# A change to a kernel

A Trainium2 kernel in raw Bass. Each change is traced through the code before it is run; then its result is given, and at the end why.

## The inputs

From the reference program:

~~~python
D_MODEL = 1024
BATCH = 1
SEQ = 128
DEPTH = 1
DEC_BATCH = 1
DEC_SEQ = 1024
PAST_LEN = 256
GRID_W = 64
W_A = 256
W_B = 256
W_C = 512
HEAD_C = 64
H_C = W_C // HEAD_C
D_MIX = W_A + W_B + W_C
CONV_A = 3
CONV_B = 31
LORA_W = 64
LORA_A = 64
N_DIR = 2
OFF_B = 4 * W_A
OFF_C = OFF_B + 3 * W_B
SHIFT_W = 3 * W_C + N_DIR * LORA_W + N_DIR * LORA_A
OFF_G = OFF_C + SHIFT_W
D_IN = OFF_G + W_C
RMS_EPS = 1e-6
LN_EPS = 1e-5
GN_EPS = 64e-5
kernel_name = "hybrid_conv_rwkv7_flow_step"
_drawn_inputs = setup_inputs
def setup_inputs(seed: int = 0) -> dict:
    key = jax.random.key(seed)
    ks = jax.random.split(key, 32)
    nrm = lambda i, shape, s: jax.random.normal(ks[i], shape, jnp.float32) * s
    L = DEPTH
    return {
        'x_prompt': nrm(0, (BATCH, SEQ, D_MODEL), 1.0),
        'x_sample': nrm(1, (DEC_BATCH, DEC_SEQ, D_MODEL), 1.0),
        'c': nrm(2, (DEC_BATCH, D_MODEL), 1.0),
        'state_rwkv': nrm(3, (DEC_BATCH, DEPTH, N_DIR, H_C, HEAD_C, HEAD_C), 0.3),
        'c_ctx': nrm(4, (D_MODEL,), 1.0),
        'ada_w': nrm(5, (L, D_MODEL, 3 * D_MODEL), 0.5 * D_MODEL ** -0.5),
        'ada_b': nrm(6, (L, 3 * D_MODEL), 0.02),
        'g_pre': 1.0 + nrm(7, (L, D_MODEL), 0.05),
        'g_post': 1.0 + nrm(8, (L, D_MODEL), 0.05),
        'w_in': nrm(9, (L, D_MODEL, D_IN), D_MODEL ** -0.5),
        'conv_a': nrm(10, (L, CONV_A, W_A), CONV_A ** -0.5),
        'conv_b': nrm(11, (L, CONV_B, W_B), CONV_B ** -0.5),
        'conv_b_bias': nrm(12, (L, W_B), 0.02),
        'ln_b_g': 1.0 + nrm(13, (L, W_B), 0.05),
        'ln_b_b': nrm(14, (L, W_B), 0.02),
        'mu': jax.random.uniform(ks[15], (L, SHIFT_W), jnp.float32, 0.1, 0.9),
        'w0': jax.random.uniform(ks[16], (L, N_DIR, W_C), jnp.float32, -4.0, 1.0),
        'w2': nrm(17, (L, N_DIR, LORA_W, W_C), 0.1 * LORA_W ** -0.5),
        'a0': nrm(18, (L, N_DIR, W_C), 0.5),
        'a2': nrm(19, (L, N_DIR, LORA_A, W_C), 0.1 * LORA_A ** -0.5),
        'k_k': 0.85 + nrm(20, (L, W_C), 0.05),
        'k_a': 1.0 + nrm(21, (L, W_C), 0.05),
        'r_k': nrm(22, (L, H_C, HEAD_C), 0.1),
        'gn_g': 1.0 + nrm(23, (L, W_C), 0.05),
        'gn_b': nrm(24, (L, W_C), 0.02),
        'w_out': nrm(25, (L, D_MIX, D_MODEL), D_MIX ** -0.5),
    }
def setup_inputs(seed=0):
    import zlib
    import numpy as np
    out = dict(_drawn_inputs(seed))
    spreads = {}
    factors = {'state_rwkv': 7.734,
     'g_post': 3.986,
     'conv_b_bias': 8.0,
     'ln_b_g': 8.0,
     'ln_b_b': 49.869,
     'w2': 4.072,
     'gn_g': 5.306,
     'gn_b': 24.182}
    for name, (base, spread) in spreads.items():
        noise = np.random.default_rng([zlib.crc32(name.encode()), seed]).standard_normal(out[name].shape)
        drawn = base * np.exp(spread * noise) if base else spread * noise
        out[name] = __import__('jax').numpy.asarray(drawn.astype(out[name].dtype))
    for name, factor in factors.items():
        out[name] = (out[name] * factor).astype(out[name].dtype)
    return out
~~~

## The kernel

This version passes the check below. Parts that the changes do not touch are left out, as marked.

~~~python
from contextlib import ExitStack
import concourse.bass as bass
from concourse import mybir
ALU = mybir.AluOpType
ACT = mybir.ActivationFunctionType
F32 = mybir.dt.float32
F32R = mybir.dt.float32r
P = 128
D_MODEL = 1024
KT = D_MODEL // P
SEQ, DEC_SEQ = 128, 1024
GRID_W = 64
# ... lines 13 to 20 left out
C = 64
PAIRS = 4
# ... lines 23 to 61 left out
def hybrid_step_kernel(nc, x_prompt, x_sample, c, state_rwkv, c_ctx, ada_w, ada_b, g_pre, g_post, w_in,
# ... lines 63 to 65 left out
    with ctx:
# ... lines 67 to 107 left out
        eyes = sb("eyes", C)
# ... lines 109 to 134 left out
        DIRS = range(2)
# ... lines 136 to 256 left out
        with nc.Block() as block:
            @block.sync
            def _(sp):
# ... lines 260 to 276 left out
                for g, tiles in enumerate(GROUPS[1:]):
# ... lines 278 to 299 left out
                for n, (kind, k) in enumerate(LOADS):
# ... lines 301 to 328 left out
            def _(pool):
# ... lines 330 to 348 left out
                for half in range(2):
                    r = slice(64 * half, 64 * half + 64)
                    link(pool.tensor_copy(eyes[r, :], blocks[r, 0, r]))
# ... lines 352 to 354 left out
                for n, (sign, base) in enumerate(((1, -1), (1, 0), (-1, -1), (-1, 0))):
                    link(pool.affine_select(out=triw[:, n, :], in_=triw[:, n, :], compare_op=ALU.is_ge, fill=0.0,
                                            base=base, pattern=[[sign, P]], channel_multiplier=-sign))
                for d in range(2):
                    for half in range(2):
                        r = slice(64 * half, 64 * half + 64)
                        for slot, kind in enumerate((0, 1, 0)):
                            link(pool.tensor_copy(tri[r, d, slot, :], triw[r, 2 * d + kind, r]))
                for n, e in enumerate((RMS_EPS, LN_EPS, KK_EPS, GN_EPS)):
# ... lines 364 to 394 left out
            def _(act):
# ... lines 396 to 401 left out
                def evict(i):
                    for half in range(2):
                        act.wait_ge(s_xt, 2 * i + half + 1)
                        act.activation(xT_half(i, half), xbank(i, half).rearrange("p (k t) -> p k t", k=4),
                                       ACT.Copy).then_inc(s_xc[0], 1)
                for g, tiles in enumerate(GROUPS):
# ... lines 408 to 418 left out
                def round_weights(p):
# ... lines 420 to 422 left out
                    act.activation(w_round[:, p % 2, :], ring[:, slot_of("z", p), :], ACT.Copy).then_inc(s_wh, 1)
                act.wait_ge(s_const, 2)
                round_weights(0)
                for at, (n, k) in enumerate(H_CUTS):
# ... lines 427 to 431 left out
                    act.activation(hi_of_h[:, k, lo:hi], lo_full[k][:, lo:hi], ACT.Copy).then_inc(s_ha, 1)
# ... lines 433 to 458 left out
                for j, kind in enumerate(TILES):
# ... lines 460 to 469 left out
                    elif kind == "xa":
                        act.activation(as3(xa[:, h, :]), z, ACT.Copy).then_inc(s_xa, 1)
                    elif kind == "ga":
                        act.activation(as3(xa[:, 2 + h, :]), z, ACT.Tanh, scale=0.5).then_inc(s_th, 1)
                    elif kind == "mix":
# ... lines 475 to 482 left out
                        act.activation(as3(dest(i)), z, ACT.Copy, scale=omu[:, i:i + 1])
                        act.activation(as3(raw[:, i % 2, :]), z, ACT.Copy).then_inc(s_raw, 1)
# ... lines 485 to 607 left out
            def _(dve):
# ... lines 609 to 631 left out
                for g, tiles in enumerate(GROUPS):
# ... lines 633 to 695 left out
                def conv_taps(g, first, last):
                    x, o = T[:, 2 + g, :], T[:, 4 + g, :]
                    order = [CONV_B // 2] + [t for t in range(CONV_B) if t != CONV_B // 2]
                    for t in order[first:last]:
# ... lines 700 to 704 left out
                        for at, n, step in ((TP, SEQ, 1), (TS, ROWS, GRID_W)):
# ... lines 706 to 709 left out
                            done = dve.scalar_tensor_tensor(out=o[:, a:b], in0=x[:, a + off * step:b + off * step], scalar=w,
                                                            in1=o[:, a:b], op0=ALU.mult, op1=ALU.add)
                        if t == order[-1]:
                            done.then_inc(s_cv, 1)
                        else:
                            link(done)
# ... lines 716 to 759 left out
                for j, kind in enumerate(TILES):
# ... lines 761 to 818 left out
        q_si = sem2("state_transposed")
        q_s0 = sem2("first_state_copied")
        q_fs = sem2("final_state_transposed")
        q_fc = sem2("final_state_copied")
        q_ns = sem2("new_state_stored")
# ... lines 824 to 847 left out
        q_kv = sem2("keys_by_token")
# ... lines 849 to 857 left out
        q_rhs = sem2("rhs_multiplied")
        q_rh = sem2("rhs_copied")
        q_U = sem2("u_multiplied")
        q_uc = sem2("u_copied")
        q_ya = sem2("outputs_begun")
        q_yb = sem2("outputs_ended")
        q_ye = sem2("outputs_added")
        q_state = sem2("state_multiplied")
        q_sa = sem2("state_added")
        q_st = sem2("state_ready")
        assert sems2 == list(range(sems2[0], sems2[0] + len(sems2)))
        lo, hi = slice(0, 64), slice(64, 128)
        HALVES = (lo, hi)
        OTHER = (hi, lo)
        G = C + 2
        take = carve()
        xw = take(2, PAIRS, G)
        av = take(2, PAIRS, C)
        LS = take(3, PAIRS, G)
        kd = take(2, PAIRS, C)
        bt = take(PAIRS, C)
        dend = take(2, 2, PAIRS)
        BK = take(2, PAIRS, 2, C)
        QK = [take(2, PAIRS, 2, C) for _ in range(2)]
        GM = [take(2, 2 * PAIRS, 2, C) for _ in range(2)]
        KBT = [take(2, 2 * PAIRS, C) for _ in range(2)]
        UV = [take(2, 2 * PAIRS, C) for _ in range(2)]
        UT = take(2 * PAIRS, C)
        Um = [take(2 * PAIRS, C) for _ in range(3)]
        X = [take(2 * PAIRS, C) for _ in range(2)]
        Y = [take(2 * PAIRS, C) for _ in range(2)]
        PX = take(2 * PAIRS, C)
        RH = take(2 * PAIRS, C)
        S = [take(2, PAIRS, C) for _ in range(2)]
        LA = LS[:, 0:3:2]
        eN = xw[:, :, :, 1:1 + C]
        eA = LA[:, :, :, 1:1 + C]
        eB = (LS[:, 0, :, 0:C], LS[:, 2, :, 2:G])
        WO_AT = 4 * W
        WO_PAST = WO_AT + 16 * D_MODEL - 18 * W + 4
        wo = zflat[:, WO_AT:WO_AT + 8 * D_MODEL].rearrange("p (k n) -> p k n", k=8)
        wo_hi = rounded("w_out_rounded", zc_at + 4 * (WO_AT + 8 * D_MODEL), 8, D_MODEL)
        wo_lo = rounded("w_out_rest", zc_at + 4 * WO_AT, 8, D_MODEL)
        WO_PARTS = 4
        WO_ORDER = (0, 1, 2, 3)
        REST_OF_WO_BY = (0, 0, 1, 1)
        s_wo = [sem(f"w_out_landed_{c}") for c in range(WO_PARTS)]
        f_wh = sem("w_out_rounded")
        f_wr = [sem("w_out_rest_by_pool"), sem("w_out_rest_by_dve")]
        def wo_part(c):
            return slice(2 * WO_ORDER[c], 2 * WO_ORDER[c] + 2)
        def rest_of_w_out(e, c):
            part = wo_part(c)
            e.wait_ge(f_wh, c + 1)
            e.tensor_tensor(wo_lo[:, part, :], wo[:, part, :], wo_hi[:, part, :].bitcast(F32),
                            ALU.subtract).then_inc(f_wr[REST_OF_WO_BY[c]], 1)
        PC, SC = SEQ // C, DEC_SEQ // C
        N = PC + SC
        STARTS = [(TP + C * i, TP + C * (PC - 1 - i)) for i in range(PC)] + \
                 [(TS + C * i, TS + C * (SC - 1 - i)) for i in range(SC)]
        def first(n, d):
            return STARTS[n][d] not in [at for pair in STARTS[:n] for at in pair]
        def chunk(tiles, n, d):
            return tiles[:, :, STARTS[n][d]:STARTS[n][d] + C]
        def bank(b):
            return ps[:, b, :].rearrange("p (h c) -> p h c", c=C)
        def by_channel(b):
            return ps[:, b, :].rearrange("p (d a c) -> p d a c", d=2, a=PAIRS)
        def head(d, g, a):
            return PAIRS * (g ^ d) + a
        def flat(t):
            return t.rearrange("p d a c -> p (d a) c")
        def earlier(e, s, value):
            if value > 0:
                e.wait_ge(s, value)
        HEADS = [(a, g) for a in range(PAIRS) for g in range(2)]
        state_out = new_state[0, 0].rearrange("d (a g) v k -> d g v a k", g=2)
        with nc.Block() as block:
            @block.sync
            def _(sp):
# ... lines 938 to 948 stand in the diff
                for c in range(WO_PARTS):
# ... lines 950 to 955 stand in the diff
                    earlier(pe, q_kv, 2 * n)
                    for which, (w, src) in enumerate(((w2s, lwT), (a2s, laT))):
                        for a in range(PAIRS):
                            for d, r in enumerate(HALVES):
                                at = C * (PAIRS * which + a)
                                last = pe.matmul(ps[:, 4 + d, at:at + C], w[r, P * a:P * a + P],
                                                 src[r, STARTS[n][d]:STARTS[n][d] + C], start=True, stop=True)
                    last.then_inc(q_lora, 1)
                def transpose_v(n):
                    earlier(pe, q_m[1], 2 * n)
                    for d in DIRS:
                        for a, g in HEADS:
                            last = pe.matmul(ps[OTHER[d], 6 + (g ^ d), C * a:C * a + C], chunk(vT, n, d)[HALVES[g], a, :],
                                             eyes[HALVES[g], :], start=True, stop=True)
                    last.then_inc(q_vt, 1)
                def gram(n, d):
                    pe.wait_ge(q_bN, 2 * (n + 1))
                    pe.wait_ge(q_kN, 2 * (n + 1))
                    pe.wait_ge(q_q, 2 * (n + 1))
                    if d == 0:
                        pe.wait_ge(q_x, 4 * (n + 1))
                    else:
                        pe.wait_ge(q_v, 2 * (n + 1))
                    for a, g in HEADS:
                        r = HALVES[g]
                        last = pe.matmul(ps[:, 4 + 2 * d + g, P * a:P * a + P], BK[r, d, a, :, :], QK[n % 2][r, d, a, :, :],
                                         start=True, stop=True)
                        if a == PAIRS - 1:
                            last.then_inc(q_g[d], 1)
                def transpose_keys(n):
                    pe.wait_ge(q_m[0], 2 * (n + 1))
                    for d in DIRS:
                        for a, g in HEADS:
                            at = C * (PAIRS * d + a)
                            last = pe.transpose(ps[:, 4 + g, at:at + C], BK[HALVES[g], d, a, :, :].rearrange("p s c -> p (s c)"),
                                                eyes[HALVES[g], :])
                    last.then_inc(q_kt, 1)
                def product(n, l):
                    pe.wait_ge(q_um[l], n + 1)
                    pe.wait_ge(q_X, 5 * n + l)
                    earlier(pe, q_F, 5 * n + l - 1)
                    for h in range(2 * PAIRS):
                        for r in HALVES:
                            last = pe.matmul(bank(0)[r, h, :], Um[l % 3][r, h, :], X[n % 2][r, h, :], start=True, stop=True)
                    last.then_inc(q_P, 1)
                def update(n, l):
                    pe.wait_ge(q_F, 5 * n + l)
                    earlier(pe, q_Y, 5 * n + l - 1)
                    if l == 1:
                        pe.wait_ge(q_Y0, n + 1)
                    for h in range(2 * PAIRS):
                        for r in HALVES:
                            last = pe.matmul(bank(1)[r, h, :], PX[r, h, :], Y[n % 2][r, h, :], start=True, stop=True)
# ... lines 1009 to 1014 stand in the diff
                    pe.wait_ge(q_v, 2 * (n + 1))
                    pe.wait_ge(q_m[0], 2 * (n + 1))
                    pe.wait_ge(q_m[1], 2 * (n + 1))
                    for cross in range(2):
                        for a in range(PAIRS):
                            for d in DIRS:
                                g = d ^ cross
                                pe.matmul(ps[HALVES[d], 2 + cross, C * a:C * a + C], QK[n % 2][HALVES[g], d, a, 0, :],
                                          state[HALVES[g], d, a, :], start=(a == 0), stop=False, skip_group_check=True)
                    rhs_keys(n, 1).then_inc(q_r1, 1)
                def rhs_end(n):
                    pe.wait_ge(q_r1, n + 1)
                    rhs_keys(n, 0).then_inc(q_rhs, 1)
                def rhs_keys(n, cross):
                    for a in range(PAIRS):
                        for d in DIRS:
                            h = PAIRS * cross + a
                            last = pe.matmul(ps[HALVES[d], 2 + cross, C * a:C * a + C], GM[n % 2][OTHER[d], d, h, 0, :],
                                             UV[n % 2][OTHER[d], d, h, :], start=False, stop=(a == PAIRS - 1),
                                             skip_group_check=True)
                    return last
                def solve(n):
                    pe.wait_ge(q_rh, n + 1)
                    pe.wait_ge(q_Y, 5 * (n + 1))
                    for h in range(2 * PAIRS):
                        for r in HALVES:
                            last = pe.matmul(bank(2)[r, h, :], Y[n % 2][r, h, :], RH[r, h, :], start=True, stop=True)
                    last.then_inc(q_U, 1)
                def outputs_begin(n):
                    state = S[min(n // PC, 1)]
                    pe.wait_ge(q_rh, n + 1)
                    for d in DIRS:
                        for a, g in HEADS:
                            r = HALVES[g]
                            last = pe.matmul(by_channel(3)[r, d, a, :], state[r, d, a, :], QK[n % 2][r, d, a, 1, :],
                                             start=((d, a) == (0, 0)), stop=False, skip_group_check=True)
                    last.then_inc(q_ya, 1)
                def outputs_end(n):
                    pe.wait_ge(q_uc, 2 * (n + 1))
                    for d in DIRS:
                        for a, g in HEADS:
                            h = head(d, g, a)
                            last = pe.matmul(by_channel(3)[HALVES[g], d, a, :], UV[n % 2][:, d, h, :], GM[n % 2][:, d, h, 1, :],
                                             start=False, stop=((d, a) == (1, PAIRS - 1)), skip_group_check=True)
                    last.then_inc(q_yb, 1)
                def new_state_part(n):
                    if n == N - 1:
                        return
                    pe.wait_ge(q_uc, 2 * (n + 1))
                    pe.wait_ge(q_kv, 2 * (n + 1))
                    for d in DIRS:
                        for a, g in HEADS:
                            h = head(d, g, a)
# ... lines 1068 to 1090 stand in the diff
                        product(n2, 2)
                    if 0 <= n3 < N:
                        new_state_part(n3)
                    if 0 <= n2 < N:
                        update(n2, 2)
                    if 0 <= n3 < N:
                        outputs_end(n3)
                    if 0 <= n2 < N:
                        product(n2, 3)
                    if 0 <= n1 < N:
                        gram(n1, 0)
                    if 0 <= n2 < N:
                        update(n2, 3)
# ... lines 1104 to 1109 stand in the diff
                        transpose_v(n0)
                    if 0 <= n2 < N:
# ... lines 1112 to 1117 stand in the diff
                        update(n2, 5)
                        rhs_end(n2)
                    if 0 <= n1 < N:
                        product(n1, 1)
                    if 0 <= n2 < N:
# ... lines 1123 to 1130 stand in the diff
            def _(act):
                def decay_tanh(n):
                    act.wait_ge(q_x, 4 * (n + 1))
                    act.activation(eN, eN, ACT.Tanh, scale=0.5).then_inc(q_tw, 1)
                def decay_shift(n):
                    act.wait_ge(q_tw, n + 1)
                    act.activation(eN, eN, ACT.Copy, bias=1.0).then_inc(q_p1, 1)
                def rate_tanh(n):
                    act.wait_ge(q_x, 4 * (n + 1))
                    act.activation(av, av, ACT.Tanh, scale=0.5).then_inc(q_ta, 1)
                def key_factor(n):
                    act.wait_ge(q_ta, n + 1)
                    earlier(act, q_kN, 2 * n)
                    earlier(act, q_bt, 2 * n)
                    for a in range(PAIRS):
                        act.activation(kd[:, :, a, :], av[:, :, a, :], ACT.Identity, bias=oka[:, a:a + 1],
                                       scale=hka[:, a:a + 1]).then_inc(q_f, 1)
                def rate(n):
                    act.wait_ge(q_f, 4 * (n + 1))
                    act.activation(av, av, ACT.Copy, bias=0.5, scale=0.5).then_inc(q_a, 1)
                def inverse_decay(n):
                    act.wait_ge(q_log, n + 1)
                    act.activation(eN, eA, ACT.Exp, scale=E_HALF / 2).then_inc(q_eN, 1)
                def decay(n):
                    act.wait_ge(q_eN, n + 1)
                    act.activation(LA, LA, ACT.Exp, scale=-E_HALF / 2).then_inc(q_eA, 1)
                def chunk_decay(n):
                    act.wait_ge(q_eA, n + 1)
                    earlier(act, q_st, n - 1)
                    for d, end in enumerate((C, 1)):
                        act.activation(dend[:, n % 2, d, :], LA[:, d, :, end], ACT.Copy).then_inc(q_dend, 1)
                def v_by_token(n):
                    act.wait_ge(q_vt, n + 1)
                    earlier(act, q_state, n - 1)
                    earlier(act, q_yb, n - 1)
                    for d in DIRS:
                        act.activation(UV[n % 2][OTHER[d], d].rearrange("p (k a) c -> p k a c", k=2),
                                       ps[OTHER[d], 6:8, 0:C * PAIRS].rearrange("p k (a c) -> p k a c", a=PAIRS),
                                       ACT.Copy).then_inc(q_v, 1)
                def round_w_out(c):
                    if c == 0:
                        act.wait_ge(q_q, 2 * N)
                        act.wait_ge(q_b, 2 * N)
                        act.wait_ge(q_bN, 2 * N)
                        act.wait_ge(q_kN, 2 * N)
                        act.wait_ge(q_bt, 2 * N)
                        act.wait_ge(q_lora, N)
                    act.wait_ge(s_wo[c], 16)
                    act.activation(wo_hi[:, wo_part(c), :], wo[:, wo_part(c), :], ACT.Copy).then_inc(f_wh, 1)
                def keys_by_token(n):
                    act.wait_ge(q_kt, n + 1)
                    earlier(act, q_state, n - 1)
                    for g in range(2):
                        act.activation(KBT[n % 2][:, :, PAIRS * g:PAIRS * g + PAIRS, :], by_channel(4 + g), ACT.Copy).then_inc(q_kv, 1)
                def gather_triangle(n):
                    earlier(act, q_um[LEVELS - 1], n)
                    for d, r in enumerate(HALVES):
                        act.wait_ge(q_m[d], 2 * (n + 1))
                        act.activation(UT[r], GM[n % 2][r, d, :, 0, :], ACT.Copy).then_inc(q_tri, 1)
                def copy_y(n, l):
                    act.wait_ge(q_Q, 5 * n + l)
                    if l < LEVELS - 1:
                        act.wait_ge(q_X, 5 * n + l + 1)
                    act.activation(Y[n % 2], bank(1), ACT.Copy).then_inc(q_Y, 1)
                def negate_rhs(n):
                    act.wait_ge(q_rhs, n + 1)
                    earlier(act, q_U, n)
                    act.activation(RH.rearrange("p (k a) c -> p k a c", k=2),
                                   ps[:, 2:4, 0:C * PAIRS].rearrange("p k (a c) -> p k a c", a=PAIRS),
                                   ACT.Copy, scale=-1.0).then_inc(q_rh, 1)
                def copy_u(n):
                    act.wait_ge(q_U, n + 1)
# ... lines 1203 to 1210 stand in the diff
                        gather_triangle(n2)
                        chunk_decay(n2)
                    if n2 == N - 1:
                        round_w_out(0)
                    if 0 <= n3 < N:
                        copy_y(n3, 4)
                    if 0 <= n1 < N:
                        decay_tanh(n1)
                        decay_shift(n1)
                        rate_tanh(n1)
# ... lines 1221 to 1229 stand in the diff
                    if 0 <= n3 < N:
                        copy_u(n3)
                    if 0 <= n2 < N:
                        copy_y(n2, 1)
                    if n2 == N - 1:
                        round_w_out(1)
# ... lines 1236 to 1241 stand in the diff
                        round_w_out(2)
                    if 0 <= n1 < N:
                        v_by_token(n1)
                    if 0 <= n2 < N:
# ... lines 1246 to 1251 stand in the diff
            def _(pool):
                pool.memset(S[0], 0.0)
                pool.memset(keep[:, :, :], 1.0).then_inc(q_bonus, 1)
                for at in (0, TP + SEQ, W - 2):
                    pool.memset(hT[:, :, at:at + 2], 0.0)
                for at in (0, G - 1):
                    pool.memset(LS[:, :, :, at:at + 1], 0.0)
                    pool.memset(xw[:, :, :, at:at + 1], 0.0)
                pool.wait_ge(q_bonus, 1)
                pool.memset(keep[:, :, 0:1], 0.0).then_inc(q_bonus, 1)
                pool.wait_ge(q_bonus, 2)
                pool.memset(keep[:, :, G - 1:G], 0.0).then_inc(q_init, 1)
                summed = [2]
                def mask_level(n, l):
                    if l == 0:
                        pool.wait_ge(q_tri, 2 * (n + 1))
                    if l < 3:
                        earlier(pool, q_P, 5 * (n - 1) + l + 3)
                    elif l == 3:
                        pool.wait_ge(q_Y0, n + 1)
                    else:
                        pool.wait_ge(q_P, 5 * n + l - 3)
                    pool.tensor_tensor(Um[l % 3], UT, lvl[:, l, :].unsqueeze(1).to_broadcast([P, 2 * PAIRS, C]),
                                       ALU.mult).then_inc(q_um[l], 1)
                def b_keys(n):
                    pool.wait_ge(q_a, n + 1)
                    for d in DIRS:
                        pool.tensor_tensor(av[:, d], av[:, d], chunk(kkT, n, d), ALU.mult).then_inc(q_b, 1)
                def keys_over_decay(n):
                    pool.wait_ge(q_kd, 2 * (n + 1))
                    pool.wait_ge(q_eN, n + 1)
                    earlier(pool, q_kt, n)
                    for d in DIRS:
                        pool.tensor_tensor(BK[:, d, :, 1 - d, :], kd[:, d], eN[:, d], ALU.mult).then_inc(q_kN, 1)
                def bonus_keys(n):
                    for d in DIRS:
                        pool.wait_ge(q_kd, 2 * n + d + 1)
                        if first(n, d):
                            pool.tensor_tensor(chunk(q, n, d), kd[:, d], chunk(rT, n, d), ALU.mult).then_inc(q_bt, 1)
                        else:
                            pool.tensor_tensor(bt, kd[:, d], chunk(rT, n, d), ALU.mult).then_inc(q_bt, 1)
                            pool.wait_ge(q_bt, 2 * n + d + 1)
                            pool.tensor_tensor(chunk(q, n, d), chunk(q, n, d), bt, ALU.add).then_inc(q_bonus, 1)
                            summed[0] += 1
                            pool.wait_ge(q_bonus, summed[0])
                def decay_state(n):
                    if n == N - 1:
                        return
                    state = S[min(n // PC, 1)]
                    pool.wait_ge(q_sa, n + 1)
                    pool.wait_ge(q_dend, 2 * (n + 1))
                    pool.tensor_tensor(flat(state), flat(state),
                                       dend[:, n % 2].rearrange("p d a -> p (d a)").unsqueeze(2).to_broadcast([P, 2 * PAIRS, C]),
                                       ALU.mult).then_inc(q_st, 1)
                for step in range(N + 3):
                    n0, n1, n2, n3 = step, step - 1, step - 2, step - 3
                    if 0 <= n3 < N:
                        decay_state(n3)
                    if 0 <= n1 < N:
                        bonus_keys(n1)
                    if 0 <= n2 < N:
                        mask_level(n2, 5)
                    if n2 == N - 1:
                        rest_of_w_out(pool, 0)
                        rest_of_w_out(pool, 1)
                    if 0 <= n1 < N:
                        mask_level(n1, 0)
                        mask_level(n1, 3)
                        mask_level(n1, 1)
                        mask_level(n1, 2)
                        mask_level(n1, 4)
                    if 0 <= n0 < N:
                        keys_over_decay(n0)
                        b_keys(n0)
            @block.vector
            def _(dve):
                biases = vec[:, VEC_ROWS["w0"][0]:VEC_ROWS["a0"][0] + VEC_ROWS["a0"][1]].rearrange("p (k d a) -> p k d a", k=2, d=2)
                def add_biases(n):
                    dve.wait_ge(q_lora, n + 1)
                    earlier(dve, q_bN, 2 * n)
                    earlier(dve, q_kN, 2 * n)
                    for d in DIRS:
                        for which, out in enumerate((eN, av)):
# ... lines 1335 to 1347 left out
                def keys(n):
                    dve.wait_ge(q_f, 4 * (n + 1))
                    for d in DIRS:
                        dve.tensor_tensor(kd[:, d], kd[:, d], chunk(kT, n, d), ALU.mult).then_inc(q_kd, 1)
                def queries(n):
# ... lines 1353 to 1355 left out
                    for d in DIRS:
                        dve.tensor_tensor(QK[n % 2][:, d, :, 0, :], chunk(kkT, n, d), eB[d], ALU.mult)
                        dve.tensor_tensor(QK[n % 2][:, d, :, 1, :], chunk(rT, n, d), eA[:, d], ALU.mult).then_inc(q_q, 1)
                def b_over_decay(n):
# ... lines 1360 to 1362 left out
                    for d in DIRS:
# ... lines 1364 to 1374 left out
                def eye8():
                    return eyes[:, :].unsqueeze(1).to_broadcast([P, 2 * PAIRS, C])
# ... lines 1377 to 1391 left out
                def add_state(n):
                    if n == N - 1:
                        return
                    state = S[min(n // PC, 1)]
# ... lines 1396 to 1398 left out
                def add_outputs(n):
                    dve.wait_ge(q_yb, n + 1)
                    for d in DIRS:
                        yc = chunk(y, n, d)
                        if first(n, d):
                            dve.tensor_copy(yc, by_channel(3)[:, d]).then_inc(q_ye, 1)
                        else:
                            dve.tensor_tensor(yc, yc, by_channel(3)[:, d], ALU.add).then_inc(q_ye, 1)
                dve.wait_ge(q_init, 1)
                for step in range(N + 3):
                    n0, n1, n2, n3 = step, step - 1, step - 2, step - 3
# ... lines 1410 to 1419 left out
                    if 0 <= n3 < N:
                        add_outputs(n3)
# ... lines 1422 to 1425 left out
                    if 0 <= n0 < N:
                        add_biases(n0)
# ... lines 1428 to 1434 left out
                    if 0 <= n0 < N:
                        sum_decays(n0)
                    if 0 <= n1 < N:
                        factor(n1, 1)
                    if 0 <= n0 < N:
                        turn_decays(n0)
                    if 0 <= n1 < N:
                        transpose_x(n1, 1)
                    if 0 <= n0 < N:
                        keys(n0)
                    if 0 <= n1 < N:
                        factor(n1, 2)
                    if 0 <= n0 < N:
                        queries(n0)
                    if 0 <= n1 < N:
                        transpose_x(n1, 2)
                    if 0 <= n0 < N:
                        b_over_decay(n0)
# ... lines 1453 to 1512 left out
        with nc.Block() as block:
# ... lines 1514 to 1622 left out
            def _(act):
                def bonus_keys(n):
                    a, cut = BLOCKS[n]
                    act.activation(q[:, a, cut], q[:, a, cut], ACT.Copy, scale=col("r_k", a)).then_inc(f_bq, 1)
# ... lines 1627 to 1651 left out
                def round_inputs(b):
                    cut = BLOCKS[4 * b][1]
                    for n in range(4 * b, 4 * b + 4):
                        act.wait_ge(f_yc, n + 1)
                        act.activation(y_hi[:, n % 4, cut], y[:, n % 4, cut], ACT.Copy).then_inc(f_yh, 1)
                    if b:
                        act.wait_ge(s_ab[1], 16)
                        act.wait_ge(f_bo, 4 * b + 4)
                        act.activation(yab_hi[:, :, cut], yab[:, :, cut], ACT.Copy).then_inc(f_ah, 1)
                bonus_keys(0)
                for n in range(4):
# ... lines 1663 to 1665 left out
                    if n == 1:
                        act.wait_ge(s_ab[0], 16)
                        act.activation(yab_first, yab[:, :, CUTS[0]], ACT.Copy).then_inc(f_ah, 1)
# ... lines 1669 to 1683 left out
            def _(pool):
# ... lines 1685 to 1691 left out
                for n, (a, cut) in enumerate(BLOCKS):
# ... lines 1693 to 1769 left out
def kernel(**inputs):
# ... lines 1771 to 1780 left out
    for i, shape in enumerate(_OUTS):
# ... lines 1782 to 1785 left out
~~~

## The check

Each version is built for the chip and then run in the instruction-level simulator with its race detector on. The run must end, and the outputs must be finite and agree with the reference within bounds. A version can fail by a data race, a semaphore race, a deadlock, NaN or inf, wrong values, a read of memory that it has not written, or a refusal by the build. The simulator fills memory that was never written with NaN and refuses most reads of bytes that still belong to an earlier tile. The race detector takes semaphore waits and drains, with what follows from them, as order. Queue order serves between TensorE's matmuls and transposes, except in the row-tile case below; on another engine it does not order a compute instruction's write after an earlier compute instruction's read, whatever the distance. It also counts as data races, when nothing orders them, two engines on one PSUM bank and 32-partition quadrant, reads included; two matmuls from different row tiles of one tiling mode into one bank and quadrant; and two Pool instructions in which different Q7 cores both read or both write the same 16 partitions, the cores being counted from each operand's start partition. A wait on an engine's compute instruction covers its earlier compute instructions. Most reads of SBUF or PSUM bytes last written under another tensor's name are refused, padding included.

## Change 1, to the kernel above

~~~diff
--- before.py
+++ after.py
@@ -938,11 +938,6 @@
                 for d in DIRS:
                     for g, r in enumerate(HALVES):
                         sp.dma_start(S[1][r, d], state_in[d, g]).then_inc(q_sl, 16)
-                sp.wait_ge(q_fc, 1)
-                for d in DIRS:
-                    for g, r in enumerate(HALVES):
-                        sp.dma_start(state_out[d, g], S[0][r, d]).then_inc(q_ns, 16)
-                sp.wait_ge(q_ns, 64)
                 sp.wait_ge(q_kd, 2 * N)
                 sp.wait_ge(q_q, 2 * N)
                 sp.wait_ge(q_bt, 2 * N)
@@ -950,6 +945,11 @@
                     at = 2 * P * WO_ORDER[c]
                     sp.dma_start(wo[:, wo_part(c), :],
                                  w_out[0, at:at + 2 * P, :].rearrange("(k p) n -> p k n", p=P)).then_inc(s_wo[c], 16)
+                sp.wait_ge(q_fc, 1)
+                for d in DIRS:
+                    for g, r in enumerate(HALVES):
+                        sp.dma_start(state_out[d, g], S[0][r, d]).then_inc(q_ns, 16)
+                sp.wait_ge(q_ns, 64)
             @block.tensor
             def _(pe):
                 def lora(n):
@@ -1009,6 +1009,8 @@
                     last.then_inc(q_Q, 1)
                 def rhs_begin(n):
                     state = S[min(n // PC, 1)]
+                    if n == 0:
+                        pe.wait_ge(q_s0, 1)
                     earlier(pe, q_st, n)
                     earlier(pe, q_sa, n)
                     earlier(pe, q_ye, 2 * n)
@@ -1068,23 +1070,20 @@
                             last = pe.matmul(by_channel(2)[HALVES[g], d, a, :], KBT[n % 2][:, d, PAIRS * g + a, :],
                                              UV[n % 2][:, d, h, :], start=True, stop=True)
                     last.then_inc(q_state, 1)
-                def turn_state(of, done):
+                def turn_state(of, b, done):
                     for d in DIRS:
                         for a, g in HEADS:
                             r = HALVES[g]
-                            last = pe.matmul(by_channel(3)[r, d, a, :], of[r, d, a, :], eyes[r, :], start=True, stop=True)
+                            last = pe.matmul(by_channel(b)[r, d, a, :], of[r, d, a, :], eyes[r, :], start=True, stop=True)
                     last.then_inc(done, 1)
                 def first_state():
                     pe.wait_ge(q_sl, 64)
-                    turn_state(S[1], q_si)
-                    pe.wait_ge(q_s0, 1)
+                    turn_state(S[1], 3, q_si)
                 def final_state():
                     pe.wait_ge(q_st, PC)
-                    pe.wait_ge(q_rh, PC + 3)
-                    turn_state(S[0], q_fs)
-                    pe.wait_ge(q_fc, 1)
+                    pe.wait_ge(q_kv, 2 * N)
+                    turn_state(S[0], 5, q_fs)
                 pe.wait_ge(q_init, 1)
-                first_state()
                 for step in range(N + 3):
                     n0, n1, n2, n3 = step, step - 1, step - 2, step - 3
                     if 0 <= n2 < N:
@@ -1104,6 +1103,8 @@
                     if 0 <= n1 < N:
                         gram(n1, 1)
                         transpose_keys(n1)
+                    if n2 == N - 1:
+                        final_state()
                     if 0 <= n2 < N:
                         product(n2, 4)
                     if 0 <= n0 < N:
@@ -1112,6 +1113,8 @@
                         update(n2, 4)
                     if 0 <= n0 < N:
                         lora(n0)
+                    if n0 == 0:
+                        first_state()
                     if 0 <= n2 < N:
                         product(n2, 5)
                         rhs_begin(n2)
@@ -1123,8 +1126,6 @@
                         solve(n2)
                     if 0 <= n1 < N:
                         update(n1, 1)
-                    if n2 == PC + 2:
-                        final_state()
                     if 0 <= n2 < N:
                         outputs_begin(n2)
             @block.scalar
@@ -1203,8 +1204,6 @@
                     for d, r in enumerate(HALVES):
                         act.activation(UV[n % 2][r, d], bank(2)[r], ACT.Copy).then_inc(q_uc, 1)
                 act.wait_ge(q_init, 1)
-                act.wait_ge(q_si, 1)
-                act.activation(S[1], by_channel(3), ACT.Copy).then_inc(q_s0, 1)
                 for step in range(N + 3):
                     n1, n2, n3 = step - 1, step - 2, step - 3
                     if 0 <= n2 < N:
@@ -1221,9 +1220,6 @@
                     if 0 <= n3 < N:
                         copy_y(n3, 5)
                         negate_rhs(n3)
-                    if n3 == PC + 2:
-                        act.wait_ge(q_fs, 1)
-                        act.activation(S[0], by_channel(3), ACT.Copy).then_inc(q_fc, 1)
                     if 0 <= n1 < N:
                         key_factor(n1)
                         inverse_decay(n1)
@@ -1236,6 +1232,9 @@
                     if 0 <= n1 < N:
                         decay(n1)
                         rate(n1)
+                    if n1 == 0:
+                        act.wait_ge(q_si, 1)
+                        act.activation(S[1], by_channel(3), ACT.Copy).then_inc(q_s0, 1)
                     if 0 <= n2 < N:
                         copy_y(n2, 2)
                     if n2 == N - 1:
@@ -1246,6 +1245,9 @@
                         copy_y(n2, 3)
                     if n2 == N - 1:
                         round_w_out(3)
+                    if n2 == N - 1:
+                        act.wait_ge(q_fs, 1)
+                        act.activation(S[0], by_channel(5), ACT.Copy).then_inc(q_fc, 1)
                     if 0 <= n1 < N:
                         keys_by_token(n1)
             @block.gpsimd
~~~

### Trace

1. The hunks, in order.
 - SP: the `q_fc` wait, the four `state_out` stores from `S[0]` and the `q_ns` wait move behind the four `wo` loads.
 - PE `rhs_begin`: adds `q_s0 >= 1` for n = 0.
 - PE `turn_state`: takes a bank `b`. `first_state` keeps bank 3 and drops its `q_s0` wait. `final_state` uses bank 5, waits `q_kv >= 2 * N` in place of `q_rh >= PC + 3`, and drops its `q_fc` wait.
 - PE loop: `first_state()` goes from before the loop to step 0 behind `lora(0)`. `final_state()` goes from `n2 == PC + 2` to `n2 == N - 1`, before `product(n2, 4)`.
 - ACT: the `S[1]` copy goes to `n1 == 0`, behind `rate`. The `S[0]` copy goes to `n2 == N - 1`, behind `round_w_out(3)`, and reads bank 5.

2. Constants. PC = 128/64 = 2, SC = 1024/64 = 16, N = 18, and the loops run steps 0 to 20. `S[min(n // PC, 1)]` is `S[0]` for n = 0, 1 and `S[1]` for n = 2 to 17.

3. First state, by hand. At step 0 PE runs `transpose_v(0)`, `lora(0)`, then `pe.wait_ge(q_sl, 64)`: four DMAs of 16 each, so 64 means that all have landed. It writes bank 3 and increments `q_si` to 1. ACT at step 1 (n1 = 0) waits `q_si` and writes `S[1]` from bank 3. Does ACT overwrite `S[1]` while PE reads it? `q_si` sits on the last matmul, and the Trainium skill's TensorE page states that matmuls complete in program order, so every read is over.

4. Does anything else touch bank 3 before the copy? `rhs_keys`, `rhs_begin` and `outputs_begin` use `2 + cross` or 3, first at n2 = 0, step 2. At step 1 the PE work is gram on banks 4 to 7, key transposes on 4 and 5, `transpose_v(1)` on 6 and 7, `lora(1)` on 4 and 5, and product and update on 0 and 1. `rhs_begin(0)` is the first to write banks 2 and 3, and waits `q_s0 >= 1` before its matmuls. `add_outputs` reads bank 3 only from step 3, behind `q_yb`. No collision on bank 3.

5. Who uses `S[1]` later without a wait on the copy? PE reads it first in `rhs_begin(2)` at step 4, after its own queue passed `q_s0` at step 2. The pool's `decay_state(2)` waits `q_sa >= 3`. The waits of `add_state` are left out; it adds bank 2's product, whose producer `new_state_part(2)` is behind the same PE wait, and `q_sa >= 3` itself comes from DVE. `S[0]`, used by n = 0 and 1, is zeroed by the pool before `q_init`, which PE still waits on. Closed as far as the printed lines go.

6. Can step 0 or 1 hang? `first_state` depends only on DMA and `q_init`. ACT's new wait stands before `v_by_token(0)`, so `gram(0, 1)`, which waits `q_v >= 2`, is delayed until ACT has `q_si`. PE issued that work at step 0, and `gram(0, 1)` is step 1, so no cycle.

7. Did the removed waits order something else? Before the loop, PE waited on ACT and ACT on PE; both still have their own `q_init` wait. At the old `n2 == PC + 2`, PE waited `q_rh >= 5`; `outputs_begin(4)` makes the same wait itself before it writes bank 3. The old final-state read of bank 3 by ACT is gone, so the `q_fc` wait that guarded that bank has nothing left to guard.

8. Final state at step 19 (n2 = 17, n3 = 16, n1 = 18, n0 = 19). PE waits `q_st >= 2`: `decay_state(0)` and `decay_state(1)`, so `S[0]` holds both chunks, and later state updates take `S[1]`. It waits `q_kv >= 36`: `keys_by_token` increments twice for each n1 from 0 to 17, reaching 36 at ACT's step 18. The target is attainable and equals the maximum.

9. Is bank 5 free? Its writers are `lora` (4 + d), `gram(n, 0)` (4 + g) and `transpose_keys` (4 + g). The last are `lora(17)` at step 17, then `gram(17, 0)` and `transpose_keys(17)` at step 18. ACT's read of the transposes ends with `q_kv` = 36. `transpose_keys(17)` itself waited `q_m[0] >= 36`, the masking of gram direction 0. The bias additions that read lora precede `q_x`, and `gram(17, 0)` waits `q_x >= 72`. At step 19 neither n1 nor n0 is in range, so no later PE writer in this block reaches bank 5. ACT's read of it follows `q_fs`. No bank clash.

10. Legality of the transposes: `by_channel(5)` is 2·4·64 = 512 fp32, one bank. For each g the operand, identity and output all use `HALVES[g]`, so row tile 0 writes partitions 0 to 63 and row tile 64 writes 64 to 127: different quadrants. Every matmul has start and stop, and accumulates nothing, so the cleared bits do no harm. It has the same shapes as bank 3.

11. Does ACT's copy into `S[0]` race? The chain is `add_state(1)` to `q_sa`, pool to `q_st`, PE wait, `q_fs`, ACT. PE's own reads of `S[0]` in `outputs_begin(1)` precede that increment in completion. Then `q_fc` releases SP's stores, and SP ends on `q_ns >= 64`, so the stores finish before the block ends.

12. Is there a cycle through the weights at step 19? ACT's `q_fc` now follows `round_w_out(3)`, which needs `s_wo[3]`. SP loads `wo` before it waits `q_fc`, so the loads wait only `q_kd`, `q_q`, `q_bt` >= 36, met by steps 17 and 18. Had the stores stayed first, this would have locked; they did not. PE's `final_state` needs `q_kv` = 36 from ACT's step 18, which is ahead of every `round_w_out`. ACT's `q_fs` wait follows `copy_y(17, 3)`, and PE issues `final_state` right after `update(17, 3)` without needing more of ACT. `copy_y(17, 4)` is at ACT's step 20, behind the copy: `product(17, 4)` and `update(17, 4)` need no ACT result beyond `copy_y(17, 3)`. No cycle.

13. Do the earlier `wo` loads lose an order given by `q_fc`? That came at step 7, while `q_kd >= 36` follows `lora(17)` on PE through `q_x`, `q_ta` and `q_f`, so it is far later. `transpose_v(17)` precedes `lora(17)` on PE, so the read of `vT` is covered as well.

14. Does `S[0]`, now live until the end, lie under `wo` or `wo_hi`? The body of `carve` is left out. In the order of `take` calls, `S[0]` stands after `Y`, `PX` and `RH` and just before `S[1]`, all in use by chunk 17 while the rounding runs. An overlay that reached `S[0]` from the front would already have covered those. No printed line gives an overlap.

15. Semaphores: `q_si`, `q_s0`, `q_fs`, `q_fc` each get one increment and have one waiter. `q_kv` has a single incrementing engine. No ambiguous wait.

16. Weighing: no fault was found. The riskiest new access is the PE write of bank 5 in `final_state`, closed by `pe.wait_ge(q_kv, 2 * N)` with `transpose_keys`' own `q_m[0]` wait. The riskiest order, stores against weight loads, is closed by SP's new sequence. The forecast is a pass, with the left-out `add_state` and `carve` lines as the remaining doubt.

Verdict before the run: it passes the check (chance of passing: 90 in 100).

### Result

The version passed the check. It also gave the right result on a Trainium2 chip.

## Why change 1 passed

A near version deadlocked:

~~~text
DeadlockException: Deadlock detected!
simulate(): machine quiescent with 42 timeline(s) still parked — deadlock:
  core 0 I-10090: parked on SemWait { wait: SyncWait { sync_type: semaphore, id: 226, ant_name: Some("inverse_copied"), wait_mode: sem_ge_imm, wait_value: Some(84), wait_reg: None }, receive_overhead_ns: 29 }
  core 0 I-11475: parked on SemWait { wait: SyncWait { sync_type: semaphore, id: 238, ant_name: Some("w_out_landed_0"), wait_mode: sem_ge_imm, wait_value: Some(16), wait_reg: None }, receive_overhead_ns: 8 }
[cut]
~~~

From that version to this one:

~~~diff
--- before.py
+++ after.py
@@ -939,9 +939,4 @@
                     for g, r in enumerate(HALVES):
                         sp.dma_start(S[1][r, d], state_in[d, g]).then_inc(q_sl, 16)
-                sp.wait_ge(q_fc, 1)
-                for d in DIRS:
-                    for g, r in enumerate(HALVES):
-                        sp.dma_start(state_out[d, g], S[0][r, d]).then_inc(q_ns, 16)
-                sp.wait_ge(q_ns, 64)
                 sp.wait_ge(q_kd, 2 * N)
                 sp.wait_ge(q_q, 2 * N)
@@ -951,4 +946,9 @@
                     sp.dma_start(wo[:, wo_part(c), :],
                                  w_out[0, at:at + 2 * P, :].rearrange("(k p) n -> p k n", p=P)).then_inc(s_wo[c], 16)
+                sp.wait_ge(q_fc, 1)
+                for d in DIRS:
+                    for g, r in enumerate(HALVES):
+                        sp.dma_start(state_out[d, g], S[0][r, d]).then_inc(q_ns, 16)
+                sp.wait_ge(q_ns, 64)
             @block.tensor
             def _(pe):
~~~

The easiest place to break was SP's order against ACT's at step 19. ACT there runs `round_w_out(0)`, which waits `s_wo[0]`, ahead of the `S[0]` copy that increments `q_fc`. With the stores ahead of the loads, SP stands at `sp.wait_ge(q_fc, 1)`, so the `wo` DMA that would raise `s_wo[0]` is never issued. SP waits for ACT, and ACT waits for SP.

The near version's message shows this: one timeline is parked on `w_out_landed_0` at 16. The other printed one, on `inverse_copied` at 84, is likely PE in `update(16, 5)`, whose `earlier(pe, q_Y, 5 * n + l - 1)` gives 80 + 4 = 84. The increment would come from `copy_y(16, 4)`, which ACT issues behind `round_w_out(0)`. The name's definition is not printed.

The passing version issues all four loads before the `q_fc` wait; they need only `q_kd`, `q_q` and `q_bt` at 36, none of which depends on the rounding. The old kernel stored first safely, because its `q_fc` came at `n3 == PC + 2`, step 7.

Bank 5 is kept clear by `pe.wait_ge(q_kv, 2 * N)`. The deciding rule, in-order waits on each queue, follows from the code and the deadlock message.

The trace in hindsight. The forecast was right. Step 12 decided it: it walked SP and ACT at step 19 and said that with the stores first "this would have locked", which the near version's deadlock bears out. Recounted, `q_kv` reaches 36 at ACT's step 18, and the old `q_fc` came at step 7. Steps 5 and 14 rested on left-out lines (`add_state`, `carve`), as did the `q_x` link in steps 9 and 13. The pass removes the doubt about those for the check, and the chip run gave the right result too.

To carry over. When a copy that releases a DMA store is moved later on one engine, look for waits it now stands behind, and check that the queue issuing that store does not hold back the very loads those waits need.
